# One transformer layer: windowed attention, bidirectional gated delta rule, and MLP

A Trainium2 kernel in Tile, and a series of changes to it. Each change is traced through the code, then its result is given.

The kernel normalises and modulates 512 tokens and 256 context tokens, projects them with split hi/lo float32r matmuls, and feeds windowed attention and a two-direction chunked delta-rule chain, followed by gated output projections and an MLP. VectorE inverts 32×32 triangular blocks in `invert` while entries of `side` and early `chain_step` calls are interleaved with it in program order. Nearly all large SBUF tiles share tag `t` of pool `sb`, with `NSLOT` slots of 4 KiB, and weights stream through `wr`, `wh` and `wl`. PSUM is split into tags `x`, `g`, `c`, `s` and `z`, which fill its eight banks. Tile derives the semaphores from the accesses, and a new tile of a tag waits until a slot of that tag is released.

## The inputs

The reference program's inputs, by name, type and shape:

~~~text
x: float32 [1, 512, 1024]
c: float32 [1, 1024]
ctx: float32 [1, 256, 1024]
c_ctx: float32 [1024]
w_ada: float32 [1, 1024, 6144]
b_ada: float32 [1, 6144]
g_norm1: float32 [1, 1024]
w_in: float32 [1, 1024, 4896]
q_norm_g: float32 [1, 64]
k_norm_g: float32 [1, 64]
attn_sink: float32 [1, 8]
conv_w: float32 [1, 3, 1536]
a_log: float32 [1, 2, 8]
dt_bias: float32 [1, 2, 8]
dn_norm_g: float32 [1, 64]
w_br_attn: float32 [1, 512, 1024]
w_br_dn: float32 [1, 512, 1024]
w_out: float32 [1, 1024, 1024]
g_norm2: float32 [1, 1024]
w_mlp1: float32 [1, 1024, 4096]
w_mlp2: float32 [1, 4096, 1024]
~~~

## The kernel

This version passes the check below.

~~~python
import numpy as np
from contextlib import ExitStack
import concourse.bass as bass
import concourse.tile as tile
from concourse import mybir
from concourse._compat import with_exitstack
F32 = mybir.dt.float32
F32R = mybir.dt.float32r
BF16 = mybir.dt.bfloat16
AF = mybir.ActivationFunctionType
ALU = mybir.AluOpType
AX = mybir.AxisListType
PSUM = bass.MemoryType.PSUM
NSLOT = 30
NWR, NWS, NPR = 4, 2, 5
P = 128
D = 1024
KT = D // P
SEQ = 512
CTX = 256
TOK = SEQ + CTX
HD = 64
NH = 8
CH = 32
NCC = CTX // CH
NCL = SEQ // CH
NC_ = NCC + NCL
WINDOW = 128
EPS = 1e-6
NEG = -1e30
SET_L, SET_E, SET_S = "natural_log_exp_and_others", "exp_and_others", "silu_and_others"
TABLES = {AF.Ln: [SET_L], AF.Exp: [SET_L, SET_E], AF.Tanh: [SET_E, SET_S], AF.Silu: [SET_S]}
T_AK, T_AV, T_AQ, T_AB = 0, 1, 2, 6
T_DK, T_DV, T_DQ, T_DZ = 7, 11, 15, 19
T_GA, T_GD = 23, 31
N_IN = 39
@with_exitstack
def tile_layer(ctx: ExitStack, tc: tile.TileContext, I: dict, out: bass.AP, dbg=None):
    nc = tc.nc
    V, A, G, PE = nc.vector, nc.scalar, nc.gpsimd, nc.tensor
    const = ctx.enter_context(tc.tile_pool(name="const", bufs=1))
    sb = ctx.enter_context(tc.tile_pool(name="sb", bufs=1))
    ps = ctx.enter_context(tc.tile_pool(name="ps", bufs=1, space=PSUM))
    dram = ctx.enter_context(tc.tile_pool(name="dram", bufs=1, space=bass.MemoryType.DRAM))
    uid = [0]
    def nm(s):
        uid[0] += 1
        return f"{s}_{uid[0]}"
    def slot(name="t"):
        return sb.tile([P, 1024], F32, tag="t", bufs=NSLOT, name=nm(name))
    def halves(name="t"):
        t = slot(name)
        return t[:, :512], t[:, 512:]
    def small(shape, name, dt=F32, bufs=4, tag=None):
        return sb.tile(shape, dt, tag=tag or name, bufs=bufs, name=nm(name))
    def xps(shape=(P, 512), name="x", tag="x"):
        return ps.tile(list(shape), F32, tag=tag, bufs=2 if tag == "x" else 1, name=nm(name))
    turn = [0]
    def gps(shape=(P, 512), name="g"):
        turn[0] += 1
        return xps(shape, name, "gc"[turn[0] % 2])
    def sps(name="s", tag="s"):
        return ps.tile([P, 2, 512], F32, tag=tag, bufs=1, name=nm(name))
    def cload(key, shape, dt=F32):
        t = const.tile(list(shape), F32, name=f"c_{key}")
        nc.sync.dma_start(out=t, in_=I[key])
        return t
    def dump(key, ap):
        if dbg is not None and key in dbg:
            nc.sync.dma_start(out=dbg[key], in_=ap)
    r32 = lambda ap: ap.bitcast(F32R)
    f32_ = lambda ap: ap.bitcast(F32)
    nosync = mybir.DependencyInfo(mybir.DependencyClass.NoSync, mybir.DependencyReason.DATA)
    actg = {"set": None, "head": None, "ops": []}
    def act(out_, in_, func, **kw):
        sets = TABLES.get(func)
        if sets and actg["set"] not in sets:
            head = A.preload_act_table_set(sets[0])
            for o in actg["ops"]:
                tc.add_manual_dep(head.ins, o.name, nosync, reason="table sets")
            actg.update(set=sets[0], head=head.ins, ops=[head.ins])
        r = A.activation(out_, in_, func, **kw)
        if sets:
            tc.add_manual_dep(r.ins, actg["head"].name, nosync, reason="table sets")
            actg["ops"].append(r.ins)
        return r
    cc = cload("cc", [P, KT, 2])
    xt = []
    for k2 in range(KT // 2):
        t = slot("x")
        nc.sync.dma_start(out=t, in_=I["xT"][k2])
        xt += [t[:, :512], t[:, 512:]]
    ct_ = []
    for k4 in range(KT // 4):
        t = slot("ctx")
        nc.sync.dma_start(out=t, in_=I["ctxT"][k4])
        ct_ += [t[:, i * 256:(i + 1) * 256] for i in range(4)]
    prm = cload("prm", [P, 188])
    ones = const.tile([P, P], F32, name="ones")
    V.memset(ones, 1.0)
    epsc = const.tile([P, 1], F32, name="epsc")
    V.memset(epsc, EPS)
    onec = const.tile([P, 1], F32, name="onec")
    V.memset(onec, 1.0)
    bada = prm[:, 0:48]
    g1 = prm[:, 48:56]
    g2 = prm[:, 56:64]
    qg = prm[:, 64:65]
    kg = prm[:, 65:66]
    gdn = prm[:, 66:67]
    sink = prm[:, 67:75]
    cw = prm[:, 75:111]
    alog = prm[:, 111:112]
    dtb = prm[:, 112:113]
    selq = prm[:, 113:145]
    scond = const.tile([P, KT, 2], F32, name="scond")
    act(scond, cc, AF.Silu)
    def sumsq(tiles, n, acc, sq):
        for i, t in enumerate(tiles):
            d = acc if i == 0 else sq[i % len(sq)]
            A.activation(d, t, AF.Square)
            if i:
                V.tensor_tensor(acc, acc, d, op=ALU.add)
    t, t_, t__ = slot("sq"), slot("sq"), slot("sq")
    sumsq(xt, SEQ, t[:, :512], [t_[:, :512], t_[:, 512:]])
    sumsq(ct_, CTX, t[:, 512:768], [t__[:, :256], t__[:, 256:512]])
    ssx = xps(name="ssx")
    PE.matmul(ssx, ones, t[:, :512], start=True, stop=True)
    ssc = xps((P, CTX), name="ssc")
    PE.matmul(ssc, ones, t[:, 512:768], start=True, stop=True)
    rx = const.tile([P, SEQ], F32, name="rx")
    rc = slot("rstd")[:, :CTX]
    act(rx, ssx, AF.Ln, bias=epsc, scale=1.0 / D)
    act(rc, ssc, AF.Ln, bias=epsc, scale=1.0 / D)
    act(rx, rx, AF.Exp, scale=-0.5)
    act(rc, rc, AF.Exp, scale=-0.5)
    def split(src, hi, lo, eng=None):
        A.activation(r32(hi), src, AF.Copy)
        (eng or V).tensor_tensor(r32(lo), src, hi, op=ALU.subtract)
    def wload(src, n=KT, pool=False):
        raw = sb.tile([P, KT, P], F32, tag="wr", bufs=NWR, name=nm("wr"))[:, :n]
        nc.sync.dma_start(out=raw, in_=src)
        if pool:
            hi, lo = (slot("w").rearrange("p (k c) -> p k c", k=KT) for _ in range(2))
        else:
            hi, lo = (sb.tile([P, KT, P], F32, tag=t, bufs=NWS, name=nm(t))[:, :n] for t in ("wh", "wl"))
        A.activation(r32(hi), raw, AF.Copy)
        V.tensor_tensor(r32(lo), raw, hi, op=ALU.subtract)
        return r32(hi), r32(lo)
    def mm3(acc, w, xs, start=True, stop=True, ks=None):
        ks = list(range(len(xs))) if ks is None else ks
        n = len(ks)
        for i, k in enumerate(ks):
            xhi, xlo = xs[i]
            PE.matmul(acc, w[0][:, k, :], xhi, start=(start and i == 0), stop=False)
            PE.matmul(acc, w[0][:, k, :], xlo, start=False, stop=False)
            PE.matmul(acc, w[1][:, k, :], xhi, start=False, stop=(stop and i == n - 1))
    c4 = const.tile([P, KT, 2, 2], F32, name="c4")
    split(scond, c4[:, :, :, 0], c4[:, :, :, 1])
    hx, hc = [], []
    early, EARLY = [], {0: T_AB, 2: T_DK}
    def modulate(kt, n, t, src, r, hi, lo):
        V.scalar_tensor_tensor(t, src, modA[:, kt, n:n + 1], r, op0=ALU.mult, op1=ALU.mult)
        A.activation(r32(hi), t, AF.Identity, bias=modS[:, kt, n:n + 1])
        V.scalar_tensor_tensor(r32(lo), t, modS[:, kt, n:n + 1], hi, op0=ALU.add, op1=ALU.subtract)
        return r32(hi), r32(lo)
    modA = const.tile([P, KT, 2], F32, name="modA")
    modS = const.tile([P, KT, 2], F32, name="modS")
    for kt in range(KT):
        rp = gps((4, 256), name="rp")
        for half in range(2):
            wa, whi, wlo = (sb.tile([P, 1024], F32, tag=t, bufs=b, name=nm(t)) for t, b in (("wr", NWR), ("wh", NWS), ("wl", NWS)))
            nc.sync.dma_start(out=wa, in_=I["wada1"][kt, half])
            split(wa, whi, wlo, G if half else V)
            for n, w in enumerate((whi, wlo)):
                for k in range(4):
                    PE.matmul(rp, r32(c4[:, half * 4 + k].rearrange("p w h -> p (w h)")), r32(w[:, k * 256:(k + 1) * 256]),
                              start=(half == n == k == 0), stop=(half == 1 and n == 1 and k == 3))
        t = slot("xn")
        row = t[0:4, 768:1024]
        V.tensor_copy(row, rp)
        mp = xps((P, 2, 2), name="mp")
        for half in range(2):
            PE.matmul(mp[:, half, :], row[:, half * P:(half + 1) * P], prm[0:4, 186:188], start=True, stop=True)
        V.tensor_scalar(modA[:, kt, :], mp[:, 0, :], bada[:, 8 + kt:9 + kt], 1.0, op0=ALU.add, op1=ALU.add)
        V.tensor_scalar(modA[:, kt, :], modA[:, kt, :], g1[:, kt:kt + 1], None, op0=ALU.mult)
        V.tensor_scalar(modS[:, kt, :], mp[:, 1, :], bada[:, kt:kt + 1], None, op0=ALU.add)
        xn, cn = t[:, :512], t[:, 512:768]
        hi, lo = halves("h")
        if kt % 2 == 0:
            hct = slot("hc")
        o = (kt % 2) * 256
        hcs = hct[:, o:o + 256], hct[:, 512 + o:768 + o]
        hx.append(modulate(kt, 0, xn, xt[kt], rx, hi, lo))
        hc.append(modulate(kt, 1, cn, ct_[kt], rc, *hcs))
        if kt in EARLY:
            early.append((wload(I["win"][EARLY[kt]], pool=True), sps("ge", "sz"[len(early)])))
        for (w, acc), k0 in zip(early, EARLY):
            for k in range(kt + 1) if kt == k0 else (kt,):
                mm3(acc[:, 0], w, [hx[k]], start=(k == 0), stop=(k == KT - 1), ks=[k])
                mm3(acc[:, 1, :CTX], w, [hc[k]], start=(k == 0), stop=(k == KT - 1), ks=[k])
        dump(f"h{kt}", hi)
    ident = cload("ident", [P, P])
    bones = cload("bones", [P, P])
    identb = const.tile([P, P], BF16, name="identb")
    V.tensor_copy(identb, ident)
    maskb = const.tile([P, 2, P], BF16, name="maskb")
    mt = slot("masks")
    nc.sync.dma_start(out=mt[:, :256], in_=I["masks"])
    V.tensor_copy(maskb, mt[:, :256].rearrange("p (d k) -> p d k", d=2))
    cost, sint = halves("cs")
    nc.sync.dma_start(out=cost, in_=I["cost"])
    nc.sync.dma_start(out=sint, in_=I["sint"])
    mi = cload("mi", [P, 2, CH])
    nmask = cload("nmask", [P, 2, CH])
    qmask = cload("qmask", [P, 4])
    def in_tile(ti, with_ctx):
        for (_, e), t in zip(early, EARLY.values()):
            if t == ti:
                return e[:, 0], e[:, 1, :CTX]
        w = wload(I["win"][ti])
        acc = gps(name="gl")
        mm3(acc, w, hx)
        if not with_ctx:
            return acc, None
        accc = gps((P, 256), name="gc")
        mm3(accc, w, hc)
        return acc, accc
    def half_slot(lst, i, name):
        if i % 2 == 0:
            lst.append(slot(name))
        return lst[-1][:, (i % 2) * 512:(i % 2) * 512 + 512]
    def qk_norm(acc, n, gain, scale):
        t = slot("raw")
        raw, sq = t[:, :n], t[:, 512:512 + n]
        rs = sq
        A.activation(sq, acc, AF.Square)
        V.tensor_scalar(raw, acc, gain, scale, op0=ALU.mult, op1=ALU.mult)
        ss = xps((P, n), name="ss")
        PE.matmul(ss, bones, sq, start=True, stop=True)
        act(rs, ss, AF.Ln, bias=epsc, scale=1.0 / HD)
        act(rs, rs, AF.Exp, scale=-0.5)
        V.tensor_tensor(raw, raw, rs, op=ALU.mult)
        return t
    def rope(t):
        qn, rot = t[:, :512], t[:, 512:]
        V.stream_shuffle(rot, qn, [(i + 16) % 32 for i in range(32)])
        G.tensor_tensor(qn, qn, cost, op=ALU.mult)
        V.tensor_tensor(rot, rot, sint, op=ALU.mult)
        V.tensor_tensor(qn, qn, rot, op=ALU.add)
        return qn
    def hilo(src, name="hl"):
        hi, lo = halves(name)
        split(src, hi, lo)
        return r32(hi), r32(lo)
    def attn_unit(qb, kv):
        rows = slice(64 * kv, 64 * kv + 64)
        b0, b1 = max(qb - 1, 0), min(qb + 1, 3)
        nb = b1 - b0 + 1
        nl = nb * P
        qs = slice(qb * P, (qb + 1) * P)
        ks = slice(b0 * P, (b1 + 1) * P)
        probs = []
        for j in range(4):
            h = kv * 4 + j
            s = sps()
            qhi, qlo = ql[j][0][rows, qs], ql[j][1][rows, qs]
            PE.matmul(s[:, 0, :nl], qhi, A_["kl"][0][rows, ks], start=True, stop=False)
            PE.matmul(s[:, 1, :CTX], qhi, A_["kc"][0][rows], start=True, stop=False)
            PE.matmul(s[:, 0, :nl], qhi, A_["kl"][1][rows, ks], start=False, stop=False)
            PE.matmul(s[:, 1, :CTX], qhi, A_["kc"][1][rows], start=False, stop=False)
            PE.matmul(s[:, 0, :nl], qlo, A_["kl"][0][rows, ks], start=False, stop=False)
            PE.matmul(s[:, 1, :CTX], qlo, A_["kc"][0][rows], start=False, stop=True)
            if qb > 0:
                PE.matmul(s[:, 0, :P], identb, maskb[:, 0, :], start=False, stop=(qb == 3))
            if qb < 3:
                PE.matmul(s[:, 0, nl - P:nl], identb, maskb[:, 1, :], start=False, stop=True)
            st = small([P, 8], "st")
            V.tensor_reduce(st[:, 0:1], s[:, 0, :nl], axis=AX.X, op=ALU.max)
            V.tensor_reduce(st[:, 1:2], s[:, 1, :CTX], axis=AX.X, op=ALU.max)
            V.tensor_tensor(st[:, 2:3], st[:, 0:1], st[:, 1:2], op=ALU.max)
            V.tensor_scalar(st[:, 3:4], st[:, 2:3], sink[:, h:h + 1], -1.0, op0=ALU.max, op1=ALU.mult)
            ng = st[:, 3:4]
            p = small([P, 640], "pr", bufs=NPR)
            act(p[:, CTX:CTX + nl], s[:, 0, :nl], AF.Exp, bias=ng, accum_out=st[:, 4:5])
            act(p[:, :CTX], s[:, 1, :CTX], AF.Exp, bias=ng, accum_out=st[:, 5:6])
            act(st[:, 6:7], sink[:, h:h + 1], AF.Exp, bias=ng)
            V.scalar_tensor_tensor(st[:, 7:8], st[:, 4:5], st[:, 5:6], st[:, 6:7], op0=ALU.add, op1=ALU.add)
            V.reciprocal(st[:, 7:8], st[:, 7:8])
            A.activation(p[:, :CTX + nl], p[:, :CTX + nl], AF.Copy, scale=st[:, 7:8])
            probs.append(p)
        pv = xps(name="pv")
        tiles = [(b * P, vt[4 + b]) for b in range(2)] + [(CTX + b * P, vt[b0 + b]) for b in range(nb)]
        for i, (off, (vhi, vlo)) in enumerate(tiles):
            pt = xps(name="pt")
            for j in range(4):
                PE.transpose(pt[:, j * P:(j + 1) * P], probs[j][:, off:off + P], ident)
            ph = small([P, 1024], "ph", bufs=2)
            split(pt, ph[:, :512], ph[:, 512:])
            phi, plo = r32(ph[:, :512]), r32(ph[:, 512:])
            PE.matmul(pv, vhi, phi, start=(i == 0), stop=False)
            PE.matmul(pv, vhi, plo, start=False, stop=False)
            PE.matmul(pv, vlo, phi, start=False, stop=(i == len(tiles) - 1))
        for j in range(4):
            split(pv[rows, j * P:(j + 1) * P], f32_(ql[j][0])[rows, qs], f32_(ql[j][1])[rows, qs])
    def conv(y, acc, n, ci):
        w = [cw[:, 3 * ci + j:3 * ci + j + 1] for j in range(3)]
        A.activation(y, acc, AF.Copy, scale=w[1])
        V.scalar_tensor_tensor(y[:, 1:], acc[:, :n - 1], w[0], y[:, 1:], op0=ALU.mult, op1=ALU.add)
        V.scalar_tensor_tensor(y[:, :n - 1], acc[:, 1:], w[2], y[:, :n - 1], op0=ALU.mult, op1=ALU.add)
    def l2n(y, scale, parts):
        n = parts[-1][1]
        t = slot("l2")
        A.activation(t[:, :n], y[:, :n], AF.Square)
        for lo, hi in parts:
            ss = xps((P, hi - lo), name="ss")
            PE.matmul(ss, bones, t[:, lo:hi], start=True, stop=True)
            act(t[:, lo:hi], ss, AF.Ln, bias=epsc)
        act(t[:, :n], t[:, :n], AF.Exp, scale=-0.5)
        if scale == 1.0:
            V.tensor_tensor(y[:, :n], y[:, :n], t[:, :n], op=ALU.mult)
        else:
            V.scalar_tensor_tensor(y[:, :n], y[:, :n], scale, t[:, :n], op0=ALU.mult, op1=ALU.mult)
    nega = const.tile([16, 1], F32, name="nega")
    act(nega, alog[0:16], AF.Exp)
    V.tensor_scalar(nega, nega, -1.0, None, op0=ALU.mult)
    gb = slot("gb")
    acc, accc = in_tile(T_AB, True)
    V.memset(gb[0:64, :TOK], 0.0)
    for src, o, n in ((acc, 0, SEQ), (accc, SEQ, CTX)):
        ad, mx = halves("ad")
        ad, mx = ad[0:16, :n], mx[0:16, :n]
        V.tensor_scalar(ad, src[0:16, :n], dtb[0:16], None, op0=ALU.add)
        V.tensor_scalar(mx, ad, 0.0, None, op0=ALU.max)
        A.activation(ad, ad, AF.Abs)
        act(ad, ad, AF.Exp, scale=-1.0)
        act(ad, ad, AF.Ln, bias=onec[0:16])
        V.tensor_tensor(mx, mx, ad, op=ALU.add)
        V.tensor_scalar(gb[0:16, o:o + n], mx, nega, None, op0=ALU.mult)
        be = gb[32:48, o:o + n]
        act(be, src[32:48, :n], AF.Exp, scale=-1.0)
        V.tensor_scalar(be, be, 1.0, None, op0=ALU.add)
        V.reciprocal(be, be)
    kT, vT = [], []
    def kv_tile(dst, ti, ci):
        acc, accc = in_tile(ti, True)
        t = slot("kv") if dst is vT else small([P, TOK], "kT")
        conv(t[:, :SEQ], acc, SEQ, ci)
        conv(t[:, SEQ:TOK], accc, CTX, ci)
        dst.append(t)
    for q in range(4):
        kv_tile(kT, T_DK + q, 4 + q)
    for q in range(4):
        act(kT[q][:, :TOK], kT[q][:, :TOK], AF.Silu)
    for q in range(4):
        l2n(kT[q], 1.0, ((0, SEQ), (SEQ, TOK)))
    def col(c):
        return SEQ + c * CH if c < NCC else (c - NCC) * CH
    def kch(q, c):
        return kT[q][:, col(c):col(c) + CH]
    def qch(q, c):
        return qT[q][:, col(c):col(c) + CH]
    def kt_ch(c, a):
        return KTt[c // 8][:, (c % 8) * P + a * HD:(c % 8) * P + (a + 1) * HD]
    def kt_ch2(c):
        return KTt[c // 8][:, (c % 8) * P:(c % 8 + 1) * P]
    def vt_ch(c):
        return VTt[c // 8][:, (c % 8) * P:(c % 8 + 1) * P]
    tri_ = slot("tri")[:, :512]
    nc.sync.dma_start(out=tri_, in_=I["tri"])
    tri = tri_.rearrange("p (n j) -> p n j", n=4)
    qsel_ = slot("qsel")[:, :512]
    nc.sync.dma_start(out=qsel_, in_=I["qsel"])
    qsel = qsel_.rearrange("p (n j) -> p n j", n=4)
    gp = xps((P, NC_, 2, 2, 2), name="gp")
    sel3 = selq.rearrange("p (q n) -> p q n", q=4)
    for c in range(NC_):
        for q in range(4):
            PE.matmul(gp[32 * q:32 * q + 32, c].rearrange("p x d a -> p (x d a)"), gb[0:64, col(c):col(c) + CH],
                      sel3[0:64, q, :], start=True, stop=True)
    gtok = const.tile([P, NC_, 2, 2], F32, name="gtok")
    btok = const.tile([P, NC_, 2, 2], F32, name="btok")
    V.tensor_copy(gtok, gp[:, :, 0])
    V.tensor_copy(btok, gp[:, :, 1])
    dump("gtok", gtok)
    eG = const.tile([P, NC_, 2, 2], F32, name="eG")
    tb = const.tile([P, NC_, 2, 2], F32, name="tb")
    egp = xps((P, 2, 2, NC_ * 2), name="egp")
    for d in range(2):
        gd_ = gtok[:, :, d, :]
        PE.matmul(egp[:, 0, d], tri[:, 2 + d, :], gd_, start=True, stop=True)
        PE.matmul(egp[:, 1, d], tri[:, d, :], gd_, start=True, stop=True)
    for d in range(2):
        act(eG[:, :, d, :], egp[:, 0, d].rearrange("p (c a) -> p c a", a=2), AF.Exp)
        act(tb[:, :, d, :], egp[:, 1, d].rearrange("p (c a) -> p c a", a=2), AF.Exp)
    V.tensor_tensor(tb, tb, btok, op=ALU.mult)
    tbq = const.tile([P, NC_ * 4, 4], F32, name="tbq")
    V.tensor_tensor(tbq, tb.rearrange("p c d a -> p (c d a)").unsqueeze(2).broadcast_to([P, NC_ * 4, 4]),
                    qmask.unsqueeze(1).broadcast_to([P, NC_ * 4, 4]), op=ALU.mult)
    egl = const.tile([P, 4, NC_, 2], F32, name="egl")
    glp = xps((P, 4, NC_, 2, 2), name="glp")
    for q in range(4):
        PE.matmul(glp[:, q].rearrange("p c d a -> p (c d a)"), qsel[:, q, :], gtok.rearrange("p c d a -> p (c d a)"),
                  start=True, stop=True)
    for a in range(2):
        act(egl[64 * a:64 * a + 64], glp[64 * a:64 * a + 64, :, :, :, a], AF.Exp)
    negA = [slot("nA") for _ in range(3)]
    qkn = [slot("qk") for _ in range(2)]
    v4 = lambda ap: ap.rearrange("p (c a i) -> p c a i", a=2, i=CH)
    for c8 in range(3):
        kk = sps("kk", "sz"[c8 % 2])
        for i in range(8):
            c = c8 * 8 + i
            for q in range(4):
                for a in range(2):
                    rows = slice(64 * a, 64 * a + 64)
                    PE.matmul(kk[32 * q:32 * q + 32, a, i * CH:(i + 1) * CH], kch(q, c)[rows], kch(q, c)[rows],
                              start=True, stop=True)
        for d in range(2):
            cs = slice(c8 * 8, c8 * 8 + 8)
            mg, mb = halves("mg")
            G.tensor_tensor(v4(mg), mi[:, d, :].unsqueeze(1).unsqueeze(1).broadcast_to([P, 8, 2, CH]),
                            gtok[:, cs, d, :].unsqueeze(3).broadcast_to([P, 8, 2, CH]), op=ALU.mult)
            G.tensor_tensor(v4(mb), nmask[:, d, :].unsqueeze(1).unsqueeze(1).broadcast_to([P, 8, 2, CH]),
                            btok[:, cs, d, :].unsqueeze(3).broadcast_to([P, 8, 2, CH]), op=ALU.mult)
            dp = xps(name="dp")
            PE.matmul(dp, tri[:, d, :], mg, start=True, stop=True)
            if c8 == 0:
                e, na, mo = slot("e")[:, :512], negA[0], d * 512
            else:
                mo = (c8 - 1) * 512
                e, na = qkn[d][:, mo:mo + 512], negA[1 + d]
            act(e, dp, AF.Exp)
            V.tensor_tensor(e, e, mb, op=ALU.mult)
            kkv = kk[:, :, 0:256].rearrange("p a (c i) -> p c a i", i=CH)
            V.tensor_tensor(v4(na[:, mo:mo + 512]), v4(e), kkv, op=ALU.mult)
    def fw(g, t):
        V.transpose(t.rearrange("p (i j) -> p i j", j=CH), negA[g].rearrange("p (m i) -> p i m", i=CH))
    def bw(g, t):
        V.transpose(t.rearrange("p (j i) -> p i j", i=CH), negA[g].rearrange("p (m i) -> p i m", i=CH))
    lowm = slot("lowm")
    nc.sync.dma_start(out=lowm, in_=I["lowm"])
    X = [slot("X") for _ in range(3)]
    X3 = [x.rearrange("p (r s) -> p r s", s=CH) for x in X]
    Xt_ = slot("Xt")
    Xt = [Xt_[:, i * 256:(i + 1) * 256] for i in range(4)]
    def invert(gs):
        for j in range(1, CH - 1):
            nr = CH - 1 - j
            tmp = [Xt[2 * g % 4 + j % 2] for g in gs]
            tv = [t[:, :nr * j].rearrange("p (r c) -> p r c", c=j) for t in tmp]
            for t, g in zip(tv, gs):
                V.tensor_tensor(t, X3[g][:, j + 1:, j:j + 1].broadcast_to([P, nr, j]),
                                X3[g][:, j:j + 1, 0:j].broadcast_to([P, nr, j]), op=ALU.mult)
            for t, g in zip(tv, gs):
                V.tensor_tensor(X3[g][:, j + 1:, 0:j], X3[g][:, j + 1:, 0:j], t, op=ALU.add)
            yield
        for g in gs:
            if g == 0:
                V.tensor_tensor(X[g], X[g], lowm, op=ALU.mult)
            V.memset(X[g][:, 0:CH * CH:CH + 1], 1.0)
        yield
    xc = {}
    def outT(g, key, fwd):
        xc[key] = dst = slot("xc")
        V.transpose(dst.rearrange("p (m i) -> p i m", i=CH), X3[g] if fwd else X3[g].rearrange("p r s -> p s r"))
    qT, qts = [], []
    szt, szs = [], []
    def q_tile(q):
        qT.append(half_slot(qts, q, "qT"))
        acc, _ = in_tile(T_DQ + q, False)
        conv(qT[q], acc, SEQ, q)
    def gate_tile(ti, t):
        acc, _ = in_tile(ti, False)
        act(t, acc, AF.Tanh, scale=0.5)
        return acc
    def z_tile(q):
        szt.append(half_slot(szs, q, "sz"))
        acc = gate_tile(T_DZ + q, szt[q])
        V.scalar_tensor_tensor(szt[q], szt[q], 1.0, acc, op0=ALU.add, op1=ALU.mult)
    ql, vt = [], []
    A_ = {}
    def k_attn():
        acc, accc = in_tile(T_AK, True)
        A_["kl"] = hilo(rope(qk_norm(acc, SEQ, kg, 1.0)), "kl")
        kvc = slot("kvc")
        split(qk_norm(accc, CTX, kg, 1.0)[:, :CTX], kvc[:, 0:256], kvc[:, 256:512])
        A_["kc"] = r32(kvc[:, 0:256]), r32(kvc[:, 256:512])
        A_["kvc"] = kvc
    def v_attn():
        acc, accc = in_tile(T_AV, True)
        kvc = A_["kvc"]
        raw = slot("vraw")
        A.activation(raw[:, :512], acc, AF.Copy)
        A.activation(raw[:, 512:768], accc, AF.Copy)
        pt = xps(name="vtp")
        for j in range(4):
            PE.transpose(pt[:, j * P:(j + 1) * P], raw[:, j * P:(j + 1) * P], ident)
        vl = hilo(pt, "vl")
        pt = xps((P, CTX), name="vtp")
        for j in range(2):
            PE.transpose(pt[:, j * P:(j + 1) * P], raw[:, 512 + j * P:512 + (j + 1) * P], ident)
        split(pt, kvc[:, 512:768], kvc[:, 768:1024])
        vt.extend(tuple(x[:, j * P:(j + 1) * P] for x in vl) for j in range(4))
        vt.extend((r32(kvc[:, 512 + j * P:512 + (j + 1) * P]), r32(kvc[:, 768 + j * P:768 + (j + 1) * P]))
                  for j in range(2))
    def q_attn(j):
        acc, _ = in_tile(T_AQ + j, False)
        ql.append(hilo(rope(qk_norm(acc, SEQ, qg, HD ** -0.5)), "ql"))
    def silu_v():
        for q in range(4):
            act(vT[q][:, :TOK], vT[q][:, :TOK], AF.Silu)
    def token_major(dst, src, grp):
        pt = xps(name="tp")
        o = col(grp * 4)
        for q in range(4):
            PE.transpose(pt[:, q * P:(q + 1) * P], src[q][:, o:o + P], ident)
        tm = slot("tm")[:, :512]
        A.activation(tm, pt, AF.Copy)
        hop = dram.tile([4, CH, 4, P], F32, tag="hop", bufs=4, name=nm("hop"))
        for j in range(4):
            nc.sync.dma_start(out=hop[:, :, j, :].rearrange("q t f -> t q f"),
                              in_=tm[32 * j:32 * j + 32].rearrange("t (q f) -> t q f", q=4))
        if grp // 2 not in dst:
            dst[grp // 2] = slot("KV")
        nc.sync.dma_start(out=dst[grp // 2][:, (grp % 2) * 512:(grp % 2) * 512 + 512],
                          in_=hop.rearrange("q t j f -> (q t) (j f)"))
    KTt, VTt = {}, {}
    def silu_q():
        for q in range(4):
            act(qT[q], qT[q], AF.Silu)
    def norm_q():
        for q in range(4):
            l2n(qT[q], HD ** -0.5, ((0, SEQ),))
    def qk_prod():
        for c8 in (1, 2):
            qk = sps("qk", "sz"[c8 % 2])
            for i in range(8):
                c = c8 * 8 + i
                for q in range(4):
                    for a in range(2):
                        rows = slice(64 * a, 64 * a + 64)
                        PE.matmul(qk[32 * q:32 * q + 32, a, i * CH:(i + 1) * CH], kch(q, c)[rows], qch(q, c)[rows],
                                  start=True, stop=True)
            qkv = qk[:, :, 0:256].rearrange("p a (c i) -> p c a i", i=CH)
            for d in range(2):
                e4 = v4(qkn[d][:, (c8 - 1) * 512:c8 * 512])
                V.tensor_tensor(e4, e4, qkv, op=ALU.mult)
    side = [lambda j=j: kv_tile(vT, T_DV + j, 8 + j) for j in range(4)] + [k_attn, v_attn]
    side += [lambda j=j: q_tile(j) for j in range(4)] + [silu_v, silu_q]
    for g in (4, 5, 0, 1, 2, 3):
        side += [lambda g=g: token_major(VTt, vT, g), lambda g=g: token_major(KTt, kT, g)]
    side += [norm_q, qk_prod] + [lambda j=j: q_attn(j) for j in range(4)]
    def run_side(n):
        for _ in range(n):
            if side:
                side.pop(0)()
    ots = [slot("ot") for _ in range(2)]
    ot = [ots[g // 2][:, (g % 2) * 512:(g % 2) * 512 + 512] for g in range(4)]
    def o_ch(c):
        c -= NCC
        return ot[c // 4][:, (c % 4) * P:(c % 4 + 1) * P]
    a2 = lambda ap: ap.rearrange("p (a v) -> p a v", a=2)
    state = [None, None]
    cut = lambda ts, n, w=1024: [t[:, i:i + n] for t in ts for i in range(0, w, n)]
    XBw, IBw, Sw, KXw = cut([slot("xb")], 256), cut([slot("ib")], 256), cut([slot("S")], 256), cut([slot("kx")], 512)
    def diag(eng, src, t):
        t = t.rearrange("p (a q i) -> p a q i", a=2, q=4)
        eng.tensor_tensor(t, a2(src).unsqueeze(2).broadcast_to([P, 2, 4, CH]),
                        qmask.unsqueeze(1).unsqueeze(3).broadcast_to([P, 2, 4, CH]), op=ALU.mult)
        return t.rearrange("p a q i -> p a (q i)")
    def chain_step(d, step):
        lat = step >= NCC
        if lat:
            c = step if d == 0 else NC_ - 1 - (step - NCC)
            src, mo = xc[1, d], (c - NCC) * 2 * CH
        else:
            c = step if d == 0 else NCC - 1 - step
            src, mo = xc[0, d], d * 512 + c * 2 * CH
        w = 2 * d + step % 2
        zt = sps("z", "z")
        xbt = diag(V, src[:, mo:mo + 2 * CH], XBw[w])
        if lat:
            ibt = diag(G, qkn[d][:, mo:mo + 2 * CH], IBw[w])
        S = state[d]
        last = step == NC_ - 1
        if not last:
            ktx = KXw[d].rearrange("p (a q f) -> p a q f", a=2, q=4)
            G.tensor_tensor(ktx, a2(kt_ch2(c)).unsqueeze(2).broadcast_to([P, 2, 4, HD]),
                            tbq[:, (c * 2 + d) * 2:(c * 2 + d) * 2 + 2, :].unsqueeze(3).broadcast_to([P, 2, 4, HD]),
                            op=ALU.mult)
        if S is not None:
            z = zt[:, :, 0:2 * HD]
            for src_ in (kch, qch) if lat else (kch,):
                o = HD if src_ is qch else 0
                for q in range(4):
                    for a in range(2):
                        rows = slice(64 * a, 64 * a + 64)
                        PE.matmul(z[32 * q:32 * q + 32, a, o:o + HD], src_(q, c)[rows], S[rows, q, :],
                                  start=True, stop=True)
            R = small([P, P], "R", bufs=3)
            for a in range(2):
                cs = slice(a * HD, a * HD + HD)
                V.scalar_tensor_tensor(R[:, cs], z[:, a, :HD], eG[:, c, d, a:a + 1], vt_ch(c)[:, cs],
                                       op0=ALU.mult, op1=ALU.subtract)
            if lat:
                zq = small([P, P], "zq", bufs=3)
                for a in (1, 0):
                    A.activation(zq[:, a * HD:(a + 1) * HD], z[:, a, HD:], AF.Copy, scale=eG[:, c, d, a:a + 1])
        else:
            R = vt_ch(c)
        u = zt[:, 1, 2 * HD:4 * HD]
        for a in range(2):
            PE.matmul(u[:, a * HD:(a + 1) * HD], xbt[:, a, :], R[:, a * HD:(a + 1) * HD], start=True, stop=True)
        us = small([P, P], "us", bufs=3)
        A.activation(us, u, AF.Copy)
        if not last:
            sn = xps((P, 256), "sn", "c")
            for q in range(4):
                for a in range(2):
                    PE.matmul(sn[64 * a:64 * a + 64, q * HD:(q + 1) * HD], ktx[:, a, q, :], us[:, a * HD:(a + 1) * HD],
                              start=True, stop=True)
            Sn = Sw[w].rearrange("p (q v) -> p q v", q=4)
            s3 = sn.rearrange("p (q v) -> p q v", q=4)
            if S is None:
                V.tensor_copy(Sn, s3)
            else:
                se = small([P, 4, HD], "se", bufs=2)
                G.tensor_tensor(se, S, egl[:, :, c, d].unsqueeze(2).broadcast_to([P, 4, HD]), op=ALU.mult)
                V.tensor_tensor(Sn, se, s3, op=ALU.subtract)
            state[d] = Sn
        if lat:
            oi = xps((P, P), "oi", "g")
            for a in range(2):
                PE.matmul(oi[:, a * HD:(a + 1) * HD], ibt[:, a, :], us[:, a * HD:(a + 1) * HD], start=True, stop=True)
            dst = o_ch(c)
            if step - NCC < NCL // 2:
                V.tensor_tensor(dst, zq, oi, op=ALU.add)
            else:
                V.tensor_tensor(zq, zq, oi, op=ALU.add)
                G.tensor_tensor(dst, dst, zq, op=ALU.add)
    fw(0, X[0])
    xb = slot("xb")
    bw(0, xb)
    V.tensor_tensor(X[0], X[0], xb, op=ALU.add)
    for n, _ in enumerate(invert([0])):
        if n % 3 == 2:
            run_side(1)
    run_side(12)
    outT(0, (0, 0), True)
    outT(0, (0, 1), False)
    G.tensor_copy(xc[0, 0][:, 512:], xc[0, 1][:, 512:])
    xc[0, 1] = xc[0, 0]
    fw(1, X[1])
    bw(2, X[2])
    step = 0
    for n, _ in enumerate(invert([1, 2])):
        if n % 4 == 3 and step < NCC:
            for d in range(2):
                chain_step(d, step)
            step += 1
        if n % 2 == 1:
            run_side(1)
    run_side(99)
    outT(1, (1, 0), True)
    outT(2, (1, 1), False)
    while step < NC_:
        for d in range(2):
            chain_step(d, step)
        step += 1
    for qb in range(4):
        for kv in range(2):
            attn_unit(qb, kv)
    xn_ = []
    for k2 in range(4):
        t = slot("xr")
        nc.sync.dma_start(out=t, in_=I["xT"][k2])
        xn_ += [t[:, :512], t[:, 512:]]
    hx.clear()
    for kt in range(KT):
        hx.append(modulate(kt, 0, small([P, 512], "gt", bufs=2), xn_[kt], rx, *halves("h")))
    modT = const.tile([P, 4, 8], F32, name="modT")
    def late_mod(grp):
        accm = slot("accm")
        for kt in range(KT):
            wa = sb.tile([P, KT, P], F32, tag="wr", bufs=NWR, name=nm("wa")).rearrange("p k c -> p (k c)")
            nc.sync.dma_start(out=wa, in_=I["wada2"][grp, kt])
            if kt == 0:
                V.tensor_scalar(accm, wa, scond[:, kt, 0:1], None, op0=ALU.mult)
            else:
                V.scalar_tensor_tensor(accm, wa, scond[:, kt, 0:1], accm, op0=ALU.mult, op1=ALU.add)
            yield
        mp = xps((P, 8), name="mpl")
        for j in range(8):
            PE.matmul(mp[:, j:j + 1], accm[:, j * P:(j + 1) * P], ones[:, 0:1], start=True, stop=True)
        V.tensor_tensor(modT[:, grp], mp, bada[:, 16 + 8 * grp:24 + 8 * grp], op=ALU.add)
    late = (x for grp in range(3) for x in late_mod(grp))
    gdt, gds = [], []
    def gate_a(ct):
        g = small([P, 512], "gt", bufs=2)
        gate_tile(T_GA + ct, g)
        V.scalar_tensor_tensor(gat[ct], g, 1.0, gat[ct], op0=ALU.add, op1=ALU.mult)
    def gate_d(ct):
        gdt.append(half_slot(gds, ct, "gd"))
        gate_tile(T_GD + ct, gdt[ct])
    gat, gas = [], []
    def br_a(ct):
        gat.append(half_slot(gas, ct, "ga"))
        w = wload(I["wbr"][0, ct], 4)
        pa = gps(name="pa")
        mm3(pa, w, ql)
        A.activation(gat[ct], pa, AF.Copy)
    for ct in range(8):
        br_a(ct)
    for q in range(4):
        z_tile(q)
    for ct in range(8):
        gate_a(ct)
        for _ in range(3):
            next(late, None)
    for _ in late:
        pass
    for ct in range(6):
        gate_d(ct)
    yd = [halves("yd") for _ in range(4)]
    gdnh = small([P, 1], "gdnh", bufs=1)
    V.tensor_scalar(gdnh, gdn, 0.5, None, op0=ALU.mult)
    for g in range(4):
        dump(f"o{g}", ot[g])
    hv = lambda ap: ap.rearrange("p (n v) -> p n v", v=HD)
    oss = small([P, 4, 8], "oss", bufs=1)
    for g in range(4):
        sq = slot("osq")[:, :512]
        A.activation(sq, ot[g], AF.Square)
        V.tensor_reduce(oss[:, g], hv(sq), axis=AX.X, op=ALU.add)
    act(oss, oss, AF.Ln, bias=epsc, scale=1.0 / HD)
    act(oss, oss, AF.Exp, scale=-0.5)
    for g in range(4):
        sq = slot("osq")[:, :512]
        V.tensor_tensor(hv(sq), hv(ot[g]), oss[:, g].unsqueeze(2).broadcast_to([P, 8, HD]), op=ALU.mult)
        pt = xps(name="otp")
        for j in range(4):
            PE.transpose(pt[:, j * P:(j + 1) * P], sq[:, j * P:(j + 1) * P], ident)
        p4 = pt.rearrange("p (c q t) -> p q c t", c=4, q=4)
        cs = slice(g * P, (g + 1) * P)
        t = slot("ydt")
        for q in range(4):
            yv = t[:, q * P:(q + 1) * P]
            V.scalar_tensor_tensor(yv.rearrange("p (c t) -> p c t", c=4), p4[:, q], gdnh,
                                   szt[q][:, cs].rearrange("p (c t) -> p c t", c=4), op0=ALU.mult, op1=ALU.mult)
            split(yv, yd[q][0][:, cs], yd[q][1][:, cs])
    dump("yd0", yd[0][0])
    for ct in range(6, 8):
        gate_d(ct)
    ys = []
    for ct in range(8):
        w = wload(I["wbr"][1, ct], 4)
        pd = gps(name="pd")
        mm3(pd, w, [(r32(a), r32(b)) for a, b in yd])
        V.scalar_tensor_tensor(gdt[ct], gdt[ct], 1.0, pd, op0=ALU.add, op1=ALU.mult)
        V.tensor_tensor(gdt[ct], gdt[ct], gat[ct], op=ALU.add)
        ys.append(hilo(gdt[ct], "y"))
    gt1h = small([P, 8], "gt1h", bufs=1)
    V.tensor_scalar(gt1h, modT[:, 0], 0.5, None, op0=ALU.mult)
    ssx = xps(name="ssx2")
    for ct in range(8):
        w = wload(I["wout"][ct])
        acc = gps(name="po")
        mm3(acc, w, ys)
        V.scalar_tensor_tensor(xn_[ct], acc, gt1h[:, ct:ct + 1], xn_[ct], op0=ALU.mult, op1=ALU.add)
        sq = slot("sq2")[:, :512]
        A.activation(sq, xn_[ct], AF.Square)
        PE.matmul(ssx, ones, sq, start=(ct == 0), stop=(ct == 7))
    dump("x10", xn_[0])
    rx = slot("rx2")[:, :512]
    act(rx, ssx, AF.Ln, bias=epsc, scale=1.0 / D)
    act(rx, rx, AF.Exp, scale=-0.5)
    mA = small([P, 8], "mA2", bufs=1)
    V.scalar_tensor_tensor(mA, modT[:, 2], 1.0, g2, op0=ALU.add, op1=ALU.mult)
    ms = []
    for kt in range(KT):
        xm = slot("xm")[:, :512]
        V.tensor_tensor(xm, xn_[kt], rx, op=ALU.mult)
        A.activation(xm, xm, AF.Identity, bias=modT[:, 1, kt:kt + 1], scale=mA[:, kt:kt + 1])
        ms.append(hilo(xm, "hm"))
    FT = 8
    for hf in range(4):
        act = []
        for f in range(FT):
            w = wload(I["wm1"][hf * FT + f])
            acc = gps(name="p1")
            mm3(acc, w, ms)
            t = slot("relu")
            r, r2 = t[:, :512], t[:, 512:]
            A.activation(r, acc, AF.Relu)
            V.tensor_tensor(r2, r, r, op=ALU.mult)
            act.append(hilo(r2, "act"))
        if hf == 0:
            for _ in late_mod(3):
                pass
        for ct in range(8):
            acc = gps(name="p2")
            w = wload(I["wm2"][ct * 4 + hf])
            mm3(acc, w, act)
            V.scalar_tensor_tensor(xn_[ct], acc, modT[:, 3, ct:ct + 1], xn_[ct], op0=ALU.mult, op1=ALU.add)
            if hf == 3:
                nc.sync.dma_start(out=out[ct], in_=xn_[ct])
def _constants():
    c = {}
    i = np.arange(P)
    c["ident"] = np.eye(P, dtype=np.float32)
    c["bones"] = (i[:, None] // 64 == i[None] // 64).astype(np.float32)
    m = np.zeros((P, 2, P), np.float32)
    m[:, 0] = np.where(i[None] >= i[:, None], 0.0, NEG)
    m[:, 1] = np.where(i[None] <= i[:, None], 0.0, NEG)
    c["masks"] = m.reshape(P, 256)
    nf = HD // 4
    fr = (np.float32(10000.0) ** (-np.arange(nf, dtype=np.float32) / np.float32(nf))).astype(np.float32)
    t = np.arange(SEQ)
    pos = np.stack([t // 64, t % 64]).astype(np.float32)
    f = np.arange(HD)
    ang = pos[f // 32][:, :] * fr[f % 16][:, None]
    sgn = np.where(f % 32 < 16, -1.0, 1.0)[:, None]
    c["cost"] = np.tile(np.cos(ang).astype(np.float32), (2, 1))
    c["sint"] = np.tile((np.sin(ang) * sgn).astype(np.float32), (2, 1))
    l, j = i[:, None], i[None]
    same = l // CH == j // CH
    tri = np.zeros((P, 4, P), np.float32)
    for n, cond in enumerate((l > j, l < j, l <= j, l >= j)):
        tri[:, n] = same & cond
    c["tri"] = tri.reshape(P, 512)
    l, j = (i % CH)[:, None], np.arange(CH)[None]
    c["mi"] = np.stack([l <= j, l >= j], 1).astype(np.float32)
    c["nmask"] = -np.stack([j >= l, j <= l], 1).astype(np.float32)
    qs = np.zeros((P, 4, P), np.float32)
    for q in range(4):
        qs[q * CH:(q + 1) * CH, q] = 1.0
    c["qsel"] = qs.reshape(P, 512)
    c["qmask"] = np.ascontiguousarray(qs[:, :, 0])
    r = np.arange(CH)
    c["lowm"] = np.tile((r[:, None] > r[None]).astype(np.float32).reshape(1, -1), (P, 1))
    return c
def pack(i):
    def blk(w):
        k, n = w.shape
        return np.ascontiguousarray(w.reshape(k // P, P, n // P, P).transpose(2, 1, 0, 3))
    cols = lambda v: v.reshape(-1, P).T
    a = {}
    x, c_, cx, cn = i["x"][0], i["c"][0], i["ctx"][0], i["c_ctx"]
    a["xT"] = np.ascontiguousarray(x.T.reshape(4, 2, P, SEQ).transpose(0, 2, 1, 3).reshape(4, P, 1024))
    a["ctxT"] = np.ascontiguousarray(cx.T.reshape(2, 4, P, CTX).transpose(0, 2, 1, 3).reshape(2, P, 1024))
    a["cc"] = np.ascontiguousarray(np.stack([cols(c_), cols(cn)], -1))
    wa = i["w_ada"][0]
    ka = wa.reshape(KT, P, 6, KT, P)
    w1 = np.stack([ka[:, :, 1], ka[:, :, 0]], 0).transpose(3, 1, 2, 0, 4)
    a["wada1"] = np.ascontiguousarray(w1.reshape(KT, 2, 4, P, 256).transpose(0, 1, 3, 2, 4).reshape(KT, 2, P, 1024))
    a["wada2"] = np.ascontiguousarray(ka[:, :, 2:].transpose(2, 0, 1, 3, 4).reshape(4, KT, P, 1024))
    w = i["w_in"][0]
    o = np.cumsum([0, 512, 128, 128, 512, 512, 512, 512, 16, 16, 1024, 1024])
    aq, ak, av, dq, dk, dv, dz, da, db, ga, gd = (w[:, o[n]:o[n + 1]] for n in range(11))
    aqp = aq.reshape(D, 2, 4, HD).transpose(0, 2, 1, 3).reshape(D, 512)
    z16 = np.zeros((D, 16), np.float32)
    ab = np.concatenate([da, z16, db, z16, np.zeros((D, 64), np.float32)], 1)
    a["win"] = blk(np.concatenate([ak, av, aqp, ab, dk, dv, dq, dz, ga, gd], 1))
    wba = i["w_br_attn"][0].reshape(2, 4, HD, D).transpose(1, 0, 2, 3).reshape(512, D)
    a["wbr"] = np.stack([blk(wba), blk(i["w_br_dn"][0])])
    a["wout"] = blk(i["w_out"][0])
    a["wm1"] = blk(i["w_mlp1"][0])
    m2 = i["w_mlp2"][0].reshape(4, 8, P, 8, P)
    a["wm2"] = np.ascontiguousarray(m2.transpose(3, 0, 2, 1, 4).reshape(32, P, KT, P))
    prm = np.zeros((P, 188), np.float32)
    prm[:, 0:48] = cols(i["b_ada"][0])
    prm[:, 48:56] = cols(i["g_norm1"][0])
    prm[:, 56:64] = cols(i["g_norm2"][0])
    prm[:, 64] = np.tile(i["q_norm_g"][0], 2)
    prm[:, 65] = np.tile(i["k_norm_g"][0], 2)
    prm[:, 66] = np.tile(i["dn_norm_g"][0], 2)
    prm[:, 67:75] = i["attn_sink"][0][None]
    prm[:, 75:111] = i["conv_w"][0].reshape(3, 12, P).transpose(2, 1, 0).reshape(P, 36)
    prm[0:16, 111] = i["a_log"][0].reshape(-1)
    prm[0:16, 112] = i["dt_bias"][0].reshape(-1)
    sel = np.zeros((64, 4, 2, 2, 2), np.float32)
    for q in range(4):
        for kind in range(2):
            for d in range(2):
                for h in range(2):
                    sel[kind * 32 + d * 8 + 2 * q + h, q, kind, d, h] = 1.0
    prm[0:64, 113:145] = sel.reshape(64, 32)
    prm[0:2, 186] = prm[2:4, 187] = 1.0
    a["prm"] = prm
    a.update(_constants())
    return a
def kernel(**inputs):
    import concourse.bacc as bacc
    from concourse.bass_utils import run_bass_kernel_spmd
    arrays = pack({k: np.asarray(v) for k, v in inputs.items()})
    nc = bacc.Bacc("TRN2", target_bir_lowering=False, num_devices=1)
    aps = {k: nc.dram_tensor(f"in_{k}", v.shape, mybir.dt.from_np(v.dtype), kind="ExternalInput").ap()
           for k, v in arrays.items()}
    out = nc.dram_tensor("out_0", (KT, P, SEQ), F32, kind="ExternalOutput").ap()
    with tile.TileContext(nc) as tc:
        tile_layer(tc, aps, out)
    r = run_bass_kernel_spmd(nc, [{f"in_{k}": v for k, v in arrays.items()}], core_ids=[0])
    o = r.results[0]["out_0"]
    return np.ascontiguousarray(o.reshape(D, SEQ).T)[None]
~~~

## The check

Each version is built for the chip and then run in the instruction-level simulator with its race detector on. The run must end, and the outputs must be finite and agree with the reference within bounds. A version can fail by a data race (a PSUM bank conflict among them), a semaphore race, a deadlock, NaN or inf, wrong values, a read of memory that it has not written, or a refusal by the build. The simulator fills memory that was never written with NaN and refuses most reads of bytes that still belong to an earlier tile. Tile gives a tile its slot at its first write; tiles of one tag take their slots in the order in which the code first writes them, while other ready work may be reordered; a deadlock over slots is found when the kernel is built.

## Change 1, to the kernel above

~~~diff
--- before.py
+++ after.py
@@ -11,7 +11,7 @@
 ALU = mybir.AluOpType
 AX = mybir.AxisListType
 PSUM = bass.MemoryType.PSUM
-NSLOT = 30
+NSLOT = 32
 NWR, NWS, NPR = 4, 2, 5
 P = 128
 D = 1024
~~~

The change raises `NSLOT` from 30 to 32, so the tag `t` ring of the `sb` pool has two more 4 KiB slots per partition. Two things are to be checked: whether all tags of `sb`, together with `const`, still fit in the SBUF usable per partition, and whether every tile of tag `t` gets a slot whose release waits on no later-written tile.

In `sb`, 32 slots of tag `t` take 128 KiB per partition. `wr` takes 16, `wh` and `wl` 8 each, `pr` 5 × 2.5 = 12.5, `ph` 8 and `kT` 4 × 3 = 12. `R`, `zq` and `us` take 1.5 each, `se` 2 and `gt` 4. That is 203 KiB before `st`, `oss` and the small columns are added.

The Trainium skill, page "SBUF — State Buffer", gives 224 KiB per partition, less 16 KiB of DMA-descriptor scratch: 208 KiB. `const` is opened first. Its tiles, among them `rx` at 2 KiB, `tbq` at 1.5 and `egl` at 0.75, come to about 9.9 KiB. Some 198 KiB remain for a pool that needs more than 203, so `sb` is about 5 KiB too large.

For the ring itself, the diff leaves the order of first writes and last reads of tag `t` as it was, and two further slots add no wait. The pool has no place in SBUF, though, so the build refuses the kernel before any slot matters.

Verdict: the build refuses it.

Result: the version was refused by the build.

~~~text
ValueError: Not enough space for pool "sb" with 203.34375 kb per partition, max_allocated=0 in MemoryType.SB. There was 197.96875 kb per partition left
  Pool allocated at kernel.py:42
  line 902, in kernel: tile_layer(tc, aps, out)
~~~

## Change 2, to the kernel above

~~~diff
--- before.py
+++ after.py
@@ -11,7 +11,7 @@
 ALU = mybir.AluOpType
 AX = mybir.AxisListType
 PSUM = bass.MemoryType.PSUM
-NSLOT = 30
+NSLOT = 32
 NWR, NWS, NPR = 4, 2, 5
 P = 128
 D = 1024
@@ -53,12 +53,14 @@
         return t[:, :512], t[:, 512:]
     def small(shape, name, dt=F32, bufs=4, tag=None):
         return sb.tile(shape, dt, tag=tag or name, bufs=bufs, name=nm(name))
-    def xps(shape=(P, 512), name="x", tag="x"):
-        return ps.tile(list(shape), F32, tag=tag, bufs=2 if tag == "x" else 1, name=nm(name))
-    turn = [0]
+    def xps(shape=(P, 512), name="x"):
+        return ps.tile(list(shape), F32, tag="x", bufs=3, name=nm(name))
+    turn = {"both": True, "n": 0}
     def gps(shape=(P, 512), name="g"):
-        turn[0] += 1
-        return xps(shape, name, "gc"[turn[0] % 2])
+        turn["n"] += 1
+        if turn["both"] and turn["n"] % 2:
+            return xps(shape, name)
+        return ps.tile(list(shape), F32, tag="g", bufs=1, name=nm(name))
     def sps(name="s", tag="s"):
         return ps.tile([P, 2, 512], F32, tag=tag, bufs=1, name=nm(name))
     def cload(key, shape, dt=F32):
@@ -223,7 +225,7 @@
         mm3(acc, w, hx)
         if not with_ctx:
             return acc, None
-        accc = gps((P, 256), name="gc")
+        accc = xps((P, 256), name="gc")
         mm3(accc, w, hc)
         return acc, accc
     def half_slot(lst, i, name):
@@ -295,9 +297,7 @@
             pt = xps(name="pt")
             for j in range(4):
                 PE.transpose(pt[:, j * P:(j + 1) * P], probs[j][:, off:off + P], ident)
-            ph = small([P, 1024], "ph", bufs=2)
-            split(pt, ph[:, :512], ph[:, 512:])
-            phi, plo = r32(ph[:, :512]), r32(ph[:, 512:])
+            phi, plo = hilo(pt, "ph")
             PE.matmul(pv, vhi, phi, start=(i == 0), stop=False)
             PE.matmul(pv, vhi, plo, start=False, stop=False)
             PE.matmul(pv, vlo, phi, start=False, stop=(i == len(tiles) - 1))
@@ -546,11 +546,11 @@
             for d in range(2):
                 e4 = v4(qkn[d][:, (c8 - 1) * 512:c8 * 512])
                 V.tensor_tensor(e4, e4, qkv, op=ALU.mult)
-    side = [lambda j=j: kv_tile(vT, T_DV + j, 8 + j) for j in range(4)] + [k_attn, v_attn]
-    side += [lambda j=j: q_tile(j) for j in range(4)] + [silu_v, silu_q]
+    side = [lambda j=j: kv_tile(vT, T_DV + j, 8 + j) for j in range(4)] + [lambda j=j: q_tile(j) for j in range(4)]
+    side += [silu_v, silu_q]
     for g in (4, 5, 0, 1, 2, 3):
         side += [lambda g=g: token_major(VTt, vT, g), lambda g=g: token_major(KTt, kT, g)]
-    side += [norm_q, qk_prod] + [lambda j=j: q_attn(j) for j in range(4)]
+    side += [norm_q, qk_prod, k_attn, v_attn] + [lambda j=j: q_attn(j) for j in range(4)]
     def run_side(n):
         for _ in range(n):
             if side:
@@ -615,7 +615,7 @@
         us = small([P, P], "us", bufs=3)
         A.activation(us, u, AF.Copy)
         if not last:
-            sn = xps((P, 256), "sn", "c")
+            sn = xps((P, 256), name="sn")
             for q in range(4):
                 for a in range(2):
                     PE.matmul(sn[64 * a:64 * a + 64, q * HD:(q + 1) * HD], ktx[:, a, q, :], us[:, a * HD:(a + 1) * HD],
@@ -630,7 +630,7 @@
                 V.tensor_tensor(Sn, se, s3, op=ALU.subtract)
             state[d] = Sn
         if lat:
-            oi = xps((P, P), "oi", "g")
+            oi = xps((P, P), name="oi")
             for a in range(2):
                 PE.matmul(oi[:, a * HD:(a + 1) * HD], ibt[:, a, :], us[:, a * HD:(a + 1) * HD], start=True, stop=True)
             dst = o_ch(c)
@@ -653,6 +653,7 @@
     xc[0, 1] = xc[0, 0]
     fw(1, X[1])
     bw(2, X[2])
+    turn["both"] = False
     step = 0
     for n, _ in enumerate(invert([1, 2])):
         if n % 4 == 3 and step < NCC:
~~~

The change sets `NSLOT` to 32, merges PSUM tag `c` into a three-deep `x`, limits `gps` to `g` from the second inversion on, moves `ph` into tag `t`, and runs `k_attn` and `v_attn` after `qk_prod`. Two things are to be checked: whether tag `t` holds the longer-lived `hc` beside the other live tiles, and whether no `x` or `g` tile's release waits on a later one.

Two more slots add 8 KiB to tag `t`, and the dropped `ph` buffers return 8 KiB. At the last `token_major` of `vT`, the tag carries eight `h`, four `hc`, `cs`, two `nA`, `X[0]`, `Xt`, two `qk`, four `kv`, two `qT` and six `KV`: 31; its transposes free the four `kv` before `tm` is written, so `tm` makes 28. At `k_attn`, with `Xt` freed by the inversion, 29 are held. `raw` and `kl` make 31; without that `raw`, a second `raw` and `kvc` make 32; without the second, `vraw` makes 32. The `accc` matmuls of `v_attn` then free `hc`. The third `q_attn` reaches 32, and the fourth's matmuls free the eight `h`.

`x` has three banks, `g` one, `s` and `z` two each: eight, all that PSUM has. In the second inversion `acc` sits in `g` and `accc` in `x`; each is drained into `raw` or `vraw` before its `ss` or `vtp` is written. `sn` and `oi` are drained by VectorE. Beside `pv`, each `pt` is drained into `ph`, which three matmuls free. A release that needs a later tile, as that of `pv` needs each `pt` after it, leaves the other `x` banks turning over, so no circular wait arises.

Verdict: it passes the check.

Result: the version passed the check.

## Change 3, on top of change 2

~~~diff
--- before.py
+++ after.py
@@ -546,11 +546,11 @@
             for d in range(2):
                 e4 = v4(qkn[d][:, (c8 - 1) * 512:c8 * 512])
                 V.tensor_tensor(e4, e4, qkv, op=ALU.mult)
-    side = [lambda j=j: kv_tile(vT, T_DV + j, 8 + j) for j in range(4)] + [lambda j=j: q_tile(j) for j in range(4)]
-    side += [silu_v, silu_q]
+    side = [lambda j=j: kv_tile(vT, T_DV + j, 8 + j) for j in range(4)] + [k_attn, v_attn]
+    side += [lambda j=j: q_tile(j) for j in range(4)] + [silu_v, silu_q]
     for g in (4, 5, 0, 1, 2, 3):
         side += [lambda g=g: token_major(VTt, vT, g), lambda g=g: token_major(KTt, kT, g)]
-    side += [norm_q, qk_prod, k_attn, v_attn] + [lambda j=j: q_attn(j) for j in range(4)]
+    side += [norm_q, qk_prod] + [lambda j=j: q_attn(j) for j in range(4)]
     def run_side(n):
         for _ in range(n):
             if side:
@@ -713,6 +713,7 @@
         A.activation(gat[ct], pa, AF.Copy)
     for ct in range(8):
         br_a(ct)
+    turn["both"] = True
     for q in range(4):
         z_tile(q)
     for ct in range(8):
~~~

The change puts `k_attn` and `v_attn` back before the `q_tile` calls in `side`, and lets `gps` alternate between `x` and `g` again after the `br_a` loop. Two things are to be checked: whether the 32 slots of tag `t` suffice while the `k_attn` and `v_attn` results stay live through `token_major`, and whether `x` still turns over while `ssx` is held across the `wout` loop.

`v_attn` is the sixth entry of `side`, so `hc` is dead before `token_major`, and `kl`, `kvc`, `vl` stay. When `run_side(12)` ends, tag `t` holds eight `h`, `cs`, those three, two `nA`, `X[0]`, `Xt`, two `qk`, two `qT` and six `KV`: 26. The two `outT` tiles make 28, and then `X[0]` and the second `xc` leave. For `q_attn`, `kv` and `nA` are gone, the inversion, which asks for no slot, frees `Xt`, and `X[1]`, `X[2]`, `xc`, `xb`, `kx`, `S` have come: 28. The third `q_attn` holds two `ql`, `raw` and its own `ql`: 32. The fourth's matmuls are the last readers of `h` and free eight.

In `v_attn` both `acc` (the 17th `gps` call) and `accc` sit in `x`, and both are copied into `vraw` before `vtp` is written.

In the `wout` loop `ssx` keeps one of three `x` slots until the `AF.Ln` after it. Every second `po` uses another and is drained by `V.scalar_tensor_tensor` into `xn_[ct]`, which reads nothing else in `x`. Two slots keep turning over.

Verdict: it passes the check.

Result: the version passed the check.

## Change 4, to the kernel above

~~~diff
--- before.py
+++ after.py
@@ -295,9 +295,7 @@
             pt = xps(name="pt")
             for j in range(4):
                 PE.transpose(pt[:, j * P:(j + 1) * P], probs[j][:, off:off + P], ident)
-            ph = small([P, 1024], "ph", bufs=2)
-            split(pt, ph[:, :512], ph[:, 512:])
-            phi, plo = r32(ph[:, :512]), r32(ph[:, 512:])
+            phi, plo = hilo(pt, "ph")
             PE.matmul(pv, vhi, phi, start=(i == 0), stop=False)
             PE.matmul(pv, vhi, plo, start=False, stop=False)
             PE.matmul(pv, vlo, phi, start=False, stop=(i == len(tiles) - 1))
~~~

The change has `attn_unit` take the split probabilities from `hilo`, in a slot of tag `t`, instead of a two-buffer tag `ph`. Two things are to be checked: whether `phi` and `plo` reach the three `pv` matmuls as the same rounded halves of `pt`, and whether tag `t` can always free a slot for each `ph` tile while `pt` and `pv` hold `x`.

`hilo(pt, "ph")` takes both 512-column halves of one `slot`, calls `split(src, hi, lo)` and returns `r32(hi), r32(lo)`. `split` writes `hi` as the float32r rounding of `pt` and `lo` as `pt` minus `hi`. Those are the operations and views that the removed lines spelled out, so the three `pv` matmuls read the same values.

In tag `t` the `ph` tiles follow the first writes of `ib` and both `ot`, which fall in step 8 of the chain. The two `KV` of the context chunks and `xc[0, 0]` are last read in step 7. With the chain still running, the tag holds four `KV`, two `qk`, two `qT`, `xb`, `ib`, `S`, `kx`, two `xc`, two `ot`, `kl`, `kvc`, `vl` and four `ql`: 23 of 30. Seven slots remain, and the rest of the chain asks for none. The `xr` and `h` tiles come after every `ph`.

Of the two `x` slots `pv` holds one and `pt` the other. `split` drains `pt` into `ph`, and three matmuls into `pv` free that `ph`. Neither release needs the next `pt` or `ph`, so a slot always comes free.

Verdict: it passes the check.

Result: the version passed the check.

## Change 5, to the kernel above

~~~diff
--- before.py
+++ after.py
@@ -546,11 +546,11 @@
             for d in range(2):
                 e4 = v4(qkn[d][:, (c8 - 1) * 512:c8 * 512])
                 V.tensor_tensor(e4, e4, qkv, op=ALU.mult)
-    side = [lambda j=j: kv_tile(vT, T_DV + j, 8 + j) for j in range(4)] + [k_attn, v_attn]
-    side += [lambda j=j: q_tile(j) for j in range(4)] + [silu_v, silu_q]
+    side = [lambda j=j: kv_tile(vT, T_DV + j, 8 + j) for j in range(4)] + [lambda j=j: q_tile(j) for j in range(4)]
+    side += [silu_v, silu_q]
     for g in (4, 5, 0, 1, 2, 3):
         side += [lambda g=g: token_major(VTt, vT, g), lambda g=g: token_major(KTt, kT, g)]
-    side += [norm_q, qk_prod] + [lambda j=j: q_attn(j) for j in range(4)]
+    side += [norm_q, qk_prod, k_attn, v_attn] + [lambda j=j: q_attn(j) for j in range(4)]
     def run_side(n):
         for _ in range(n):
             if side:
~~~

The change moves `k_attn` and `v_attn` in `side` from before the `q_tile` calls to after `qk_prod`, just ahead of the `q_attn` calls. Two things are to be checked: whether the 30 slots of tag `t` suffice with `hc` live until `v_attn`, and whether the `g` and `c` tiles of the moved `in_tile` calls can be released between those of `chain_step` without a circular wait.

`k_attn` is now the third `side` entry of the second inversion, after every `token_major` and after `chain_step` 0. With `Xt` freed, tag `t` carries eight `h`, four `hc`, `cs`, six `KV`, `X[1]`, `X[2]`, two `qk`, two `qT`, `xc[0, 0]`, `xb`, `kx` and `S`: 29. `raw` is the thirtieth. The split into `kl` needs a thirty-first, and only that split frees `raw`.

`gps` calls 28 to 31 are the `accc` of `k_attn` in `g`, the `acc` and `accc` of `v_attn` in `c` and `g`, and the `acc` of `q_attn(0)` in `c`. Call 28 drains into a second `raw` and call 29 into `vraw`, both later in tag `t` than `kl`. So `g` and `c` stay held: `v_attn` cannot finish with `hc`, and `q_attn(0)` cannot finish with `h` and `cs`.

The `sn` of step 2 follows call 31 in `c`, so the chain halts and keeps `KV`, `qk`, `qT`, `xc[0, 0]`, `xb`, `kx`, `S`. `X[1]` and `X[2]` wait for `outT`, whose tiles also follow `kl`. All thirty holders wait behind `kl`: a deadlock.

Verdict: it deadlocks.

Result: the version deadlocked.

~~~text
DeadlockException: Deadlock detected!
Tile gc_307_2319 (needed by I-2320, InstMatmult from kernel.py::155) is waiting for a slot of tag 'g' of pool 'ps' (bufs=1); all of that tag's slots are held by gc_286_2169.
Tile wh_330_2484 (needed by I-2486, InstActivation from kernel.py::147) is waiting for a slot of tag 'wh' of pool 'sb' (bufs=2); all of that tag's slots are held by wh_304_2290, wh_313_2370.
Tile wr_823_5654 (needed by I-5655, InstDMACopy from kernel.py::142) is waiting for a slot of tag 'wr' of pool 'sb' (bufs=4); all of that tag's slots are held by wr_329_2482, wr_336_2536, wr_353_2650, wr_819_5634.
[cut]
~~~

## Change 6, on top of change 2

~~~diff
--- before.py
+++ after.py
@@ -11,7 +11,7 @@
 ALU = mybir.AluOpType
 AX = mybir.AxisListType
 PSUM = bass.MemoryType.PSUM
-NSLOT = 32
+NSLOT = 30
 NWR, NWS, NPR = 4, 2, 5
 P = 128
 D = 1024
@@ -713,6 +713,7 @@
         A.activation(gat[ct], pa, AF.Copy)
     for ct in range(8):
         br_a(ct)
+    turn["both"] = True
     for q in range(4):
         z_tile(q)
     for ct in range(8):
~~~

The change lowers `NSLOT` from 32 back to 30 and lets `gps` alternate between `x` and `g` again after the `br_a` loop. Two things are to be checked: whether 30 slots of tag `t` carry the late `k_attn` and `v_attn`, with `hc` live until then, and whether the later `gps` tiles can share `x` with `ssx` and the other `xps` tiles without a circular wait.

As in the version it starts from, `k_attn` follows `qk_prod` in the second inversion, after `chain_step` 0. Once `Xt` is freed, tag `t` holds eight `h`, four `hc`, `cs`, six `KV`, `X[1]`, `X[2]`, two `qk`, two `qT`, `xc[0, 0]`, `xb`, `kx` and `S`: 29. `raw` takes the thirtieth slot, the last. The split into `kl` needs another, and only that split frees `raw`.

`turn["both"]` is False there. The `acc` of `v_attn` fills the single `g` and waits for `vraw`, later in tag `t` than `kl`; `q_attn(0)` gets no `g`, so `h` and `cs` stay. In `x`, the `ss` of the context keys needs a second `raw`, also after `kl`. The `sn` of step 1 and the `accc` of `v_attn` follow that `ss`, so the chain's tiles and `hc` stay. `X[1]` and `X[2]` wait for `outT`, whose tiles follow `kl`. The circle is closed.

After `br_a`, `ssx` would leave two `x` slots, and each `gps` tile there is drained without a later `x` tile. The deadlock stands before that point.

Verdict: it deadlocks.

Result: the version deadlocked.

~~~text
DeadlockException: Deadlock detected!
Tile wh_330_2484 (needed by I-2486, InstActivation from kernel.py::149) is waiting for a slot of tag 'wh' of pool 'sb' (bufs=2); all of that tag's slots are held by wh_304_2290, wh_313_2370.
Tile wr_823_5654 (needed by I-5655, InstDMACopy from kernel.py::144) is waiting for a slot of tag 'wr' of pool 'sb' (bufs=4); all of that tag's slots are held by wr_329_2482, wr_336_2536, wr_353_2650, wr_819_5634.
[cut]
~~~

## Change 7, on top of change 2

~~~diff
--- before.py
+++ after.py
@@ -653,7 +653,6 @@
     xc[0, 1] = xc[0, 0]
     fw(1, X[1])
     bw(2, X[2])
-    turn["both"] = False
     step = 0
     for n, _ in enumerate(invert([1, 2])):
         if n % 4 == 3 and step < NCC:
@@ -713,6 +712,7 @@
         A.activation(gat[ct], pa, AF.Copy)
     for ct in range(8):
         br_a(ct)
+    turn["both"] = True
     for q in range(4):
         z_tile(q)
     for ct in range(8):
~~~

The change removes `turn["both"] = False` before the second inversion and sets it `True` after the `br_a` loop, so `gps` alternates between `x` and `g` throughout. Two things are to be checked: whether `in_tile` results held in `x` leave room for the `ss` and `vtp` tiles their release needs, and whether `sn` and `oi` of `chain_step` wait on no `x` tile that needs them to finish.

Before `k_attn`, `gps` is called 19 times: eight `rp`, three for `kT`, four for `vT`, four in `q_tile`. So the `acc` of `k_attn` is call 20, in `g`, and that of `v_attn` call 21, in `x`. In `k_attn` only `accc` sits in `x` beside the two `ss`. In `v_attn` `acc` and `accc` both sit in `x` and are copied into `vraw` before `vtp` is written. With `Xt` freed by the inversion, tag `t` then holds eight `h`, four `hc`, `cs`, six `KV`, `X[1]`, `X[2]`, two `qk`, two `qT`, `xc`, `xb`, `kx`, `S`, `kl` and `kvc`: 31 of 32, so `vraw` has a slot. Each `q_attn` reads its `acc` into `raw` before its `ss`.

`sn` is computed from `ktx` and `us`, `oi` from `ibt` and `us`, and VectorE drains both. The `x` tiles that the `side` entries of the second inversion put ahead of them come from `h`, `hc`, weights, `raw`, `vraw` and the `l2` tiles of `norm_q`; none reads the chain's state or `ot`, so none needs the `sn` or `oi` behind it.

After `br_a`, `turn["both"]` is True already. `ssx` leaves two `x` slots to `po`, which VectorE drains into `xn_[ct]`.

Verdict: it passes the check.

Result: the version passed the check.
